# A change to a kernel

A Trainium2 kernel in Tile for eight cores. Each change is traced through the code before it is run; then its result is given, and at the end why.

## The inputs

From the reference program:

~~~python
D_MODEL = 1024
BATCH = 1
SEQ = 128
DEPTH = 2
DEC_BATCH = 1
DEC_SEQ = 128
PAST_LEN = 128
GRID_W = 64
N_MIXERS = 2
N_CONV_LAYERS = (DEPTH + 1) // 2
N_ATTN_LAYERS = DEPTH // 2
CONV_WIDTH = 31
CONV_PAD = CONV_WIDTH // 2
N_HEADS = 16
N_KV_HEADS = 4
HEAD_DIM = 64
GQA_GROUP = N_HEADS // N_KV_HEADS
ATTN_WIDTH = N_HEADS * HEAD_DIM
WINDOW = 128
BAND_BLOCK = WINDOW
ROPE_THETA = 10000.0
ROPE_PAIRS = HEAD_DIM // 4
N_EXPERTS = 64
N_EXPERT_GROUPS = 8
TOPK_GROUPS = 4
TOP_K = 8
D_EXPERT = 256
D_SHARED = 256
ROUTED_SCALE = 2.5
MOE_BLOCK = 128
NORM_EPS = 1e-6
N_ADA = 6
kernel_name = 'hybrid_conv_swa_moe_diffusion_step'
~~~

The reference program's inputs, by name, type and shape, before any split over the cores:

~~~text
x_prompt: bfloat16 [1, 128, 1024]
x_sample: bfloat16 [1, 128, 1024]
cache_k: bfloat16 [1, 1, 128, 4, 64]
cache_v: bfloat16 [1, 1, 128, 4, 64]
c: bfloat16 [1, 1024]
c_ctx: bfloat16 [1024]
ada_w: bfloat16 [2, 1024, 6144]
ada_b: bfloat16 [2, 6144]
norm_mix: bfloat16 [2, 1024]
norm_ffn: bfloat16 [2, 1024]
conv_w1: bfloat16 [1, 1024, 2048]
conv_b1: bfloat16 [1, 2048]
conv_dw: bfloat16 [1, 31, 1024]
conv_dw_b: bfloat16 [1, 1024]
conv_norm: bfloat16 [1, 1024]
conv_w2: bfloat16 [1, 1024, 1024]
conv_b2: bfloat16 [1, 1024]
attn_wqkv: bfloat16 [1, 1024, 1536]
attn_q_norm: bfloat16 [1, 64]
attn_k_norm: bfloat16 [1, 64]
attn_sink: bfloat16 [1, 16]
attn_wo: bfloat16 [1, 1024, 1024]
router_w: bfloat16 [2, 1024, 64]
router_bias: bfloat16 [2, 64]
exp_w_gate: bfloat16 [2, 64, 1024, 256]
exp_w_up: bfloat16 [2, 64, 1024, 256]
exp_w_down: bfloat16 [2, 64, 256, 1024]
sh_w_gate: bfloat16 [2, 1024, 256]
sh_w_up: bfloat16 [2, 1024, 256]
sh_w_down: bfloat16 [2, 256, 1024]
~~~

## The kernel

This version passes the check below.

~~~python
import numpy as np
import concourse.bass as bass
from concourse import mybir
from concourse.kernels.custom_comms.mesh import tile_mesh_allgather_device, tile_mesh_alltoall_device
BF = mybir.dt.bfloat16
F32 = mybir.dt.float32
ACT = mybir.ActivationFunctionType
ALU = mybir.AluOpType
AX = mybir.AxisListType
M8 = ("core_a", "core_b", "hbm")
G = [list(range(8))]
EPS = 1e-6
NE = 8
NPE = 21
DEPTH = 5
def input_shard_spec():
    return {
        "ada_w": (None, None, M8),
        "ada_b": (None, M8),
        "conv_dw": (None, None, M8),
        "conv_dw_b": (None, M8),
        "cache_k": (None, None, None, ("core_a", "core_b"), None),
        "cache_v": (None, None, None, ("core_a", "core_b"), None),
        "attn_sink": (None, M8),
        "exp_w_gate": (None, M8, None, None),
        "exp_w_up": (None, M8, None, None),
        "exp_w_down": (None, M8, None, None),
        "sh_w_gate": (None, None, M8),
        "sh_w_up": (None, None, M8),
        "sh_w_down": (None, M8, None),
    }
def _rope_tables():
    inv = 10000.0 ** (-np.arange(16, dtype=np.float32) / np.float32(16))
    t = np.arange(128)
    row, col = (t // 64).astype(np.float32), (t % 64).astype(np.float32)
    out = np.zeros((128, 2, 64), np.float32)
    for i, pos in enumerate((row, col)):
        ang = pos[:, None] * inv[None, :].astype(np.float32)
        c, s = np.cos(ang), np.sin(ang)
        o = 32 * i
        out[:, 0, o:o + 16] = c
        out[:, 0, o + 16:o + 32] = c
        out[:, 1, o:o + 16] = -s
        out[:, 1, o + 16:o + 32] = s
    return out.reshape(128, 128)
def _slot_tables():
    t = np.zeros((128, 192), np.float32)
    t[:, 0:64] = np.arange(64)
    t[:, 64:] = np.arange(128)[:, None] < np.arange(128)[None, :]
    return t
class Loader:
    def __init__(self, tc, depth):
        self.tc, self.depth, self.sent = tc, depth, []
    def __call__(self, out, in_):
        d = self.tc.nc.sync.dma_start(out=out, in_=in_)
        if len(self.sent) >= self.depth:
            self.tc.add_manual_dep(
                d.ins, self.sent[-self.depth].ins.name,
                mybir.DependencyInfo(mybir.DependencyClass.Sync, mybir.DependencyReason.DATA),
                reason="load depth")
        self.sent.append(d)
        return d
def kernel(tc, ins, outs):
    nc = tc.nc
    E = mybir.EngineType
    with (
        tc.sbuf_pool(name="const", bufs=1) as cp,
        tc.sbuf_pool(name="wk", bufs=1) as wk,
        tc.sbuf_pool(name="b2p", bufs=10) as b2p,
        tc.sbuf_pool(name="f4p", bufs=5) as f4p,
        tc.sbuf_pool(name="ew", bufs=8) as ewp,
        tc.sbuf_pool(name="hp", bufs=2) as hp,
        tc.psum_pool(name="accp", bufs=1) as accp,
        tc.psum_pool(name="bank", bufs=6) as bankp,
        tc.manual_schedule(engines={E.PE, E.DVE, E.Activation}),
    ):
        pid = nc.sync.partition_id()
        pidv = nc.vector.partition_id()
        pidp = nc.gpsimd.partition_id()
        load = Loader(tc, DEPTH)
        V, A_, P_, T = nc.vector, nc.scalar, nc.gpsimd, nc.tensor
        def bank(shape=(128, 512), dt=F32):
            return bankp.tile(list(shape), dt, name="bk")
        def f4():
            return f4p.tile([128, 8, 129], F32, name="f4")
        def b2():
            return b2p.tile([128, 8, 128], BF, name="b2")
        turns = [0, 0, 0]
        def turn(s):
            turns[s] ^= 1
            return f"x{s}{turns[s]}"
        def gather(s, out, in_):
            tile_mesh_allgather_device(tc, out, in_, "R p f -> S p R f", replica_groups=G, stream=turn(s))
        def kp(a):
            return a.rearrange("(k p) f -> p k f", p=128)
        def ew():
            return ewp.tile([128, 3, 2048], BF, name="ew")
        early = ew()[:].rearrange("p a b -> p (a b)")
        xt = early[:, 0:2048].rearrange("p (s f) -> p s f", s=2)
        dg = early[:, 2048:2048 + 31 * 128].rearrange("p (j f) -> p j f", j=31)
        r8 = lambda a: a.rearrange("(r c) -> r c", c=128)
        va = wk.tile([32, 128], BF, name="va")
        vb_ = wk.tile([96, 128], BF, name="vbb")
        V.memset(va[:], 0.0)
        V.memset(vb_[:], 0.0)
        aw = [ew()[:].rearrange("p a b -> p (a b)").rearrange("p (k f) -> p k f", k=8) for l in range(2)]
        awv = [kp(ins["ada_w"][l]) for l in range(2)]
        sy = nc.sync
        for q in range(4):
            sy.dma_start(out=aw[0][:, 2 * q:2 * q + 2], in_=awv[0][:, 2 * q:2 * q + 2])
            if q == 0:
                A_.dma_start(out=va[0:8], in_=r8(ins["c_ctx"][:]))
                A_.dma_start(out=va[8:16], in_=r8(ins["c"][0]))
                A_.dma_start(out=va[16:28], in_=ins["ada_b"].rearrange("l (r c) -> (l r) c", c=128))
        sy.dma_start(out=xt[:, 0], in_=ins["x_prompt"][0])
        sy.dma_start(out=xt[:, 1], in_=ins["x_sample"][0])
        P_.dma_start(out=vb_[43:59], in_=ins["norm_mix"].rearrange("l (r c) -> (l r) c", c=128))
        b1 = ins["conv_b1"][0].rearrange("(h r c) -> h r c", h=2, c=128)
        w1 = wk.tile([128, 8, 2, 128], BF, name="w1")
        w1v = ins["conv_w1"][0].rearrange("(k p) (h c) -> p k h c", p=128, h=2)
        for h in range(2):
            load(w1[:, :, 1 - h], w1v[:, :, 1 - h, bass.ds(pid * 128, 128)])
        P_.dma_start(out=vb_[0:31], in_=ins["conv_dw"][0])
        P_.dma_start(out=vb_[59:75], in_=ins["norm_ffn"].rearrange("l (r c) -> (l r) c", c=128))
        P_.dma_start(out=vb_[32:40], in_=r8(ins["conv_norm"][0]))
        sy.dma_start(out=vb_[31:32], in_=ins["conv_dw_b"][:, :])
        sy.dma_start(out=vb_[40:41], in_=r8(ins["conv_b2"][0])[bass.ds(pid, 1)])
        sy.dma_start(out=vb_[41:42], in_=b1[0, bass.ds(pid, 1)])
        sy.dma_start(out=vb_[42:43], in_=b1[1, bass.ds(pid, 1)])
        w2 = wk.tile([128, 8, 128], BF, name="w2")
        load(w2[:], kp(ins["conv_w2"][0])[:, :, bass.ds(pid * 128, 128)])
        for q in range(4):
            load(aw[1][:, 2 * q:2 * q + 2], awv[1][:, 2 * q:2 * q + 2])
        rw = [wk.tile([128, 8, 64], BF, name=f"rw{l}") for l in range(2)]
        shg = [wk.tile([128, 8, 64], BF, name=f"shg{l}") for l in range(2)]
        shd = [wk.tile([64, 1024], BF, name=f"shd{l}") for l in range(2)]
        def load_small(l):
            load(rw[l][:], kp(ins["router_w"][l]))
            load(shg[l][:, :, 0:32], kp(ins["sh_w_gate"][l]))
            load(shg[l][:, :, 32:64], kp(ins["sh_w_up"][l]))
            load(shd[l][32:64], ins["sh_w_down"][l])
        load_small(0)
        load_small(1)
        rb = wk.tile([128, 2, 64], BF, name="rb")
        load(rb[:], ins["router_bias"][:, :].partition_broadcast(128))
        wq = wk.tile([128, 8, 256], BF, name="wq")
        wqv = kp(ins["attn_wqkv"][0])
        load(wq[:, :, 0:128], wqv[:, :, bass.ds(pid * 128, 128)])
        kvh = pid // 2
        load(wq[:, :, 128:192], wqv[:, :, bass.ds(kvh * 64 + 1024, 64)])
        load(wq[:, :, 192:256], wqv[:, :, bass.ds(kvh * 64 + 1280, 64)])
        def load_experts(l):
            res = []
            for e in range(NE):
                w = ew()
                gu = w[:, 0:2].rearrange("p a b -> p (a b)").rearrange("p (k f) -> p k f", k=8)
                for q in range(4):
                    for i, nm in enumerate(("exp_w_gate", "exp_w_up")):
                        load(gu[:, 2 * q:2 * q + 2, 256 * i:256 * i + 256], kp(ins[nm][l, e])[:, 2 * q:2 * q + 2])
                d = w[:, 2].rearrange("p (k f) -> p k f", k=2)
                v = kp(ins["exp_w_down"][l, e])
                for q in range(2):
                    for h in range(2):
                        load(d[:, q, 512 * h:512 * h + 512], v[:, q, 512 * h:512 * h + 512])
                res.append(w)
            return res
        wo = wk.tile([128, 8, 128], BF, name="wo")
        load(wo[:], kp(ins["attn_wo"][0])[:, :, bass.ds(pid * 128, 128)])
        kc = wk.tile([128, 2, 64], BF, name="kc")
        vc = wk.tile([128, 64], BF, name="vc")
        for i in range(2):
            load(kc[:, i], ins["cache_k"][0, 0, :, 0])
        load(vc[:], ins["cache_v"][0, 0, :, 0])
        nw = wk.tile([128, 3, 64], BF, name="nw")
        load(nw[:, 0], ins["attn_q_norm"][0].partition_broadcast(128))
        load(nw[:, 1], ins["attn_q_norm"][0].partition_broadcast(128))
        load(nw[:, 2], ins["attn_k_norm"][0].partition_broadcast(128))
        snk = wk.tile([128, 2], BF, name="snk")
        load(snk[:], ins["attn_sink"][0].partition_broadcast(128))
        rope_d = nc.inline_tensor(_rope_tables(), name="rope_tab")
        rope = wk.tile([128, 2, 64], F32, name="rope")
        load(rope[:].rearrange("p a b -> p (a b)"), rope_d[:, :])
        tab_d = nc.inline_tensor(_slot_tables(), name="slot_tab")
        tab = wk.tile([128, 192], F32, name="tab")
        load(tab[:], tab_d[:, :])
        ex0 = load_experts(0)
        ident_f = cp.tile([128, 128], F32, name="ident_f")
        P_.memset(ident_f[:], 0.0)
        P_.affine_select(out=ident_f[:], in_=ident_f[:], compare_op=ALU.not_equal, fill=1.0, base=0,
                         pattern=[[-1, 128]], channel_multiplier=1)
        ident = cp.tile([128, 128], BF, name="ident")
        V.tensor_copy(ident[:], ident_f[:])
        tri = cp.tile([128, 128], BF, name="tri")
        ones = cp.tile([128, 128], BF, name="ones")
        V.memset(ones[:], 1.0)
        one = cp.tile([128, 1], BF, name="one")
        V.memset(one[:], 1.0)
        mhalf = cp.tile([128, 1], F32, name="mhalf")
        V.memset(mhalf[:], -0.5)
        upad = [wk.tile([128, 2, 158], BF, name=f"upad{s}") for s in range(2)]
        uf = [wk.tile([128, 158], F32, name=f"uf{s}") for s in range(2)]
        for s in range(2):
            V.memset(upad[s][:], 0.0)
            V.memset(uf[s][:], 0.0)
        vp = bank((128, 32), BF)
        T.transpose(vp[:], va[:], ident[0:32, 0:32])
        vec = cp.tile([128, 32], F32, name="vec")
        V.tensor_copy(vec[:], vp[:])
        sc32 = cp.tile([128, 16], F32, name="sc32")
        A_.activation(sc32[:], vec[:, 0:16], ACT.Silu)
        sc = cp.tile([128, 2, 16], BF, name="sc")
        V.tensor_copy(sc[:, 0], sc32[:])
        V.tensor_tensor(sc[:, 1], sc32[:], sc[:, 0], ALU.subtract)
        scv = sc[:].rearrange("p x (s k) -> p k x s", s=2)
        vec2 = cp.tile([128, 96], F32, name="vec2")
        def ada_own(l):
            ps = bank((128, 6, 4))
            for k in range(8):
                for j in range(6):
                    T.matmul(ps[:, j].rearrange("p (x s) -> p x s", x=2), aw[l][:, k, 128 * j:128 * j + 128], scv[:, k],
                             start=(k == 0 and j == 0), stop=(k == 7), skip_group_check=True)
            own = wk.tile([128, 6, 2], F32, name=f"adao{l}")
            V.tensor_tensor(own[:], ps[:, :, 0:2],
                            vec[:, 16 + 6 * l:22 + 6 * l].unsqueeze(2).to_broadcast([128, 6, 2]), ALU.add)
            V.tensor_tensor(own[:], own[:], ps[:, :, 2:4], ALU.add)
            al = cp.tile([128, 8, 12], F32, name=f"ada{l}")
            gather(2, al[:], own[:].rearrange("p j s -> p (j s)"))
            return al
        def ada_use(l, al):
            av = al[:].rearrange("p r (j s) -> p (r j) s", s=2)
            A = []
            sh = []
            for n, (shift, scale, gcol) in enumerate(((0, 1, 43 + 8 * l), (3, 4, 59 + 8 * l))):
                a = cp.tile([128, 8, 2], F32, name=f"A{l}{n}")
                V.scalar_tensor_tensor(a[:], av[:, 8 * scale:8 * scale + 8], 1.0,
                                       vec2[:, gcol:gcol + 8].unsqueeze(2).to_broadcast([128, 8, 2]), ALU.add, ALU.mult)
                A.append(a)
                st = cp.tile([128, 2, 8, 2], BF, name=f"sh{l}{n}")
                sh.append(st)
            mine = cp.tile([128, 6, 1, 2], F32, name=f"mine{l}")
            def rest():
                for n, shift in enumerate((0, 3)):
                    s_ = av[:, 8 * shift:8 * shift + 8]
                    V.tensor_copy(sh[n][:, 0], s_)
                    V.tensor_tensor(sh[n][:, 1], s_, sh[n][:, 0], ALU.subtract)
                V.tensor_copy(mine[:], av.rearrange("p (i r) s -> p i r s", r=8)[:, :, bass.ds(pidv, 1)])
            return (av, mine[:, :, 0], A, sh), rest
        def rstd_r(s, ssum):
            r = wk.tile([128, 1], F32, name=f"rstd{s}")
            V.tensor_scalar(r[:], ssum, 1.0 / 1024.0, EPS, ALU.mult, ALU.add)
            P_.tensor_tensor(r[:], r[:], mhalf[:], ALU.pow)
            return r
        def gathered_r(s, full):
            ssum = wk.tile([128, 1], F32, name=f"ssum{s}")
            V.tensor_reduce(ssum[:], full[:, :, 128], AX.X, ALU.add)
            return rstd_r(s, ssum[:])
        def r_bcast(s, r):
            ps = bank((128, 128))
            T.matmul(ps[:], r[:].to_broadcast([128, 128]), ident_f[:], start=True, stop=True)
            rs = wk.tile([128, 128], F32, name=f"rs{s}")
            A_.copy(rs[:], ps[:])
            return rs
        def exchange(s, own):
            sq = wk.tile([128, 128], BF, name=f"sqo{s}")
            A_.square(sq[:], own[:, 0:128])
            yield 0.5, 0.1
            ps = bank((128, 1))
            T.matmul(ps[:], sq[:], one[:], start=True, stop=True)
            V.tensor_copy(own[:, 128:129], ps[:])
            full = f4()
            gather(s, full[:], own[:])
            return full
        def scale_split(s, full, A):
            ya, hi, lo = f4(), b2(), b2()
            for q in range(4):
                sl = slice(2 * q, 2 * q + 2)
                V.tensor_tensor(ya[:, sl, 0:128], full[:, sl, 0:128], A[:, sl, s:s + 1].to_broadcast([128, 2, 128]), ALU.mult)
                A_.copy(hi[:, sl], ya[:, sl, 0:128])
                if q < 2:
                    P_.tensor_tensor(lo[:, sl], ya[:, sl, 0:128], hi[:, sl], ALU.subtract)
                yield 0, 0.35
            for q in range(2, 4):
                sl = slice(2 * q, 2 * q + 2)
                V.tensor_tensor(lo[:, sl], ya[:, sl, 0:128], hi[:, sl], ALU.subtract)
            return hi, lo
        def bcast_shift(sh, w, n, name):
            ps = bank((128, 2, n))
            for s in range(2):
                for x in range(2):
                    for d in range(8):
                        T.matmul(ps[:, s], sh[:, x, d, s:s + 1].to_broadcast([128, 128]), w[:, d],
                                 start=(x == 0 and d == 0), stop=(x == 1 and d == 7))
                    if n == 256:
                        yield 0, 0.9
            out = cp.tile([128, 2, n], F32, name=name)
            V.tensor_copy(out[:], ps[:])
            return out
        rwf = [wk.tile([128, 8, 64], F32, name=f"rwf{l}") for l in range(2)]
        rwf1 = rwf[1]
        def rw_f32(l, copy):
            copy(rwf[l][:], rw[l][:])
        def moe_pre(l, s, ada, full, shrw, box):
            av, mine, A, sh = ada
            def t(shape, name):
                return wk.tile(list(shape), F32, name=f"{name}{s}")
            r = gathered_r(s, full)
            ya = f4()
            for q in range(4):
                sl = slice(2 * q, 2 * q + 2)
                V.tensor_tensor(ya[:, sl, 0:128], full[:, sl, 0:128], A[1][:, sl, s:s + 1].to_broadcast([128, 2, 128]), ALU.mult)
            yield 0, 1.4
            rs = r_bcast(s, r)
            yield 0.3, 0.1
            lg = bank((128, 64))
            for d in range(8):
                T.matmul(lg[:], ya[:, d, 0:128], rwf[l][:, d], start=(d == 0), stop=(d == 7))
            th = t((128, 64), "th")
            V.scalar_tensor_tensor(th[:], lg[:], r[:], shrw[:, s], ALU.mult, ALU.add)
            A_.activation(th[:], th[:], ACT.Tanh, scale=0.5)
            yield 0.2, 1.0
            h = b2()
            def hpart(qs):
                for q in qs:
                    sl = slice(2 * q, 2 * q + 2)
                    V.tensor_mul(full[:, sl, 0:128], full[:, sl, 0:128], rs[:].unsqueeze(1).to_broadcast([128, 2, 128]))
                    for d in range(2 * q, 2 * q + 2):
                        A_.activation(h[:, d], full[:, d, 0:128], ACT.Identity, bias=av[:, 24 + d, s:s + 1], scale=A[1][:, d, s:s + 1])
            hpart((0,))
            scr = t((128, 64), "scr")
            V.tensor_scalar(scr[:], th[:], 0.5, 0.5, ALU.mult, ALU.add)
            ch = t((128, 64), "ch")
            V.tensor_tensor(ch[:], scr[:], rb[:, l], ALU.add)
            yield 0, 0.75
            hpart((1,))
            m8 = t((128, 8, 8), "m8")
            chg = ch[:].rearrange("p (g e) -> p g e", e=8)
            for q in range(8):
                V.max(m8[:, q], chg[:, q])
            yield 0, 0.75
            hpart((2,))
            gs = t((128, 8), "gs")
            V.tensor_tensor(gs[:], m8[:, :, 0], m8[:, :, 1], ALU.add)
            yield 0, 0.75
            hpart((3,))
            box["h"] = h
            g8 = t((128, 8), "g8")
            V.max(g8[:], gs[:])
            yield 0, 0.75
            gm = t((128, 8), "gm")
            V.tensor_scalar(gm[:], gs[:], g8[:, 3:4], -1e30, ALU.is_lt, ALU.mult)
            V.tensor_tensor(chg, chg, gm[:].unsqueeze(2).to_broadcast([128, 8, 8]), ALU.add)
            t8 = t((128, 8), "t8")
            W = t((128, 64), "W")
            den = t((128, 1), "den")
            V.max(t8[:], ch[:])
            yield 0.2, 0.5
            msk = t((128, 8), "msk")
            V.tensor_scalar(msk[:], ch[:, bass.ds(pidv * 8, 8)], t8[:, 7:8], None, ALU.is_ge)
            mb = wk.tile([128, 8], BF, name=f"mb{s}")
            V.tensor_copy(mb[:], msk[:])
            yield 0.1, 0.5
            cum = bank((128, 2, 8))
            T.matmul(cum[:, 0], tri[:], mb[:], start=True, stop=True)
            T.matmul(cum[:, 1], ones[:], mb[:], start=True, stop=True)
            rk = t((128, 8), "rk")
            V.tensor_scalar(rk[:], msk[:], -1e4, 1e4, ALU.mult, ALU.add)
            V.scalar_tensor_tensor(W[:], ch[:], t8[:, 7:8], scr[:], ALU.is_ge, ALU.mult, accum_out=den[:])
            V.tensor_tensor(rk[:], cum[:, 0], rk[:], ALU.add)
            box["cum"], box["rk"] = cum, rk
            S = wk.tile([128, 8, 64], BF, name=f"S{s}")
            V.tensor_tensor(S[:], tab[:, 0:64].unsqueeze(1).to_broadcast([128, 8, 64]), rk[:].unsqueeze(2).to_broadcast([128, 8, 64]), ALU.is_equal)
            box["S"] = S
            rd = t((128, 1), "rd")
            V.reciprocal(rd[:], den[:])
            wo_ = t((128, 8), "wown")
            V.tensor_scalar(wo_[:], W[:, bass.ds(pidv * 8, 8)], rd[:], 1.25, ALU.mult, ALU.mult)
            whl = wk.tile([128, 2, 8], BF, name=f"whl{s}")
            V.tensor_copy(whl[:, 0], wo_[:])
            V.tensor_tensor(whl[:, 1], wo_[:], whl[:, 0], ALU.subtract)
            box["whl"] = whl
            yield 0, 0.75
        def slots_of(s, S, whl):
            ST = wk.tile([128, 4, 128], BF, name=f"ST{s}")
            wsl = wk.tile([128, 4], F32, name=f"wsl{s}")
            Sf = S[:].rearrange("p e c -> p (e c)")
            tp = bank((128, 4, 128), BF)
            for p in range(4):
                T.transpose(tp[:, p], Sf[:, 128 * p:128 * p + 128], ident[:])
            A_.copy(ST[:], tp[:])
            ws = bank((128, 64))
            for p in range(4):
                T.matmul(ws[:, 16 * p:16 * p + 16], Sf[:, 128 * p:128 * p + 128], whl[:].rearrange("p x e -> p (x e)"), start=True, stop=True)
            wsc = wk.tile([128, 64], F32, name=f"wsc{s}")
            V.tensor_copy(wsc[:], ws[:])
            for h in range(2):
                V.tensor_tensor(wsl[64 * h:64 * h + 64], wsc[64 * h:64 * h + 64, h:64:18], wsc[64 * h:64 * h + 64, 8 + h:64:18], ALU.add)
            return ST, wsl
        def moe_sparse(l, s, box, experts, accs):
            while side.get("moe"):
                yield 0.2, 0
            side["moe"] = True
            h = box["h"]
            acc = accp.tile([128, 8, 128], F32, name="acc")
            accs.append(acc)
            hT = b2()
            for q in range(2):
                tp = bank((128, 4, 128), BF)
                for d in range(4):
                    T.transpose(tp[:, d], h[:, 4 * q + d], ident[:])
                (A_.copy if q else V.tensor_copy)(hT[:, 4 * q:4 * q + 4], tp[:])
            yield 0, 0.6
            sp = bank((64, 128))
            for d in range(8):
                T.matmul(sp[:], shg[l][:, d], h[:, d], start=(d == 0), stop=(d == 7))
            sh_s = wk.tile([64, 2, 128], F32, name=f"sh_s{s}")
            A_.activation(sh_s[32:64, 0], sp[0:32], ACT.Tanh, scale=0.5)
            A_.mul(sh_s[32:64, 1], sp[0:32], 0.5)
            sh_h = wk.tile([64, 128], BF, name=f"sh_h{s}")
            V.scalar_tensor_tensor(sh_s[32:64, 0], sh_s[32:64, 0], 1.0, sh_s[32:64, 1], ALU.add, ALU.mult)
            V.tensor_tensor(sh_h[32:64], sp[32:64], sh_s[32:64, 0], ALU.mult)
            yield 0, 0.6
            yield from moe_round(l, s, hT, box["S"], box["whl"], acc, experts, sh_h)
        def moe_round(l, s, hT, S, whl, acc, experts, sh_h):
            Sf = S[:].rearrange("p e c -> p (e c)")
            def pick(p):
                xg = b2()
                for q in range(2):
                    ps = bank((128, 4, 128))
                    for d in range(4):
                        T.matmul(ps[:, d], hT[:, 4 * q + d], Sf[:, 128 * p:128 * p + 128], start=True, stop=True)
                    (A_.copy if q else V.tensor_copy)(xg[:, 4 * q:4 * q + 4], ps[:])
                return xg
            def gate_up(p, gu, xg, ds):
                for d in ds:
                    for h in range(2):
                        w = experts[2 * p + h][:, 0:2].rearrange("p a b -> p (a b)").rearrange("p (k f) -> p k f", k=8)
                        T.matmul(gu[64 * h:64 * h + 64], xg[:, d, 64 * h:64 * h + 64], w[:, d], start=(d == 0), stop=(d == 7))
            def act(p, gu):
                sg = hp.tile([128, 256], F32, name="sg")
                A_.activation(sg[:], gu[:, 0:256], ACT.Tanh, scale=0.5)
                V.scalar_tensor_tensor(sg[:], sg[:], 1.0, gu[:, 0:256], ALU.add, ALU.mult)
                hh = hp.tile([128, 2, 128], BF, name="hh")
                V.scalar_tensor_tensor(hh[:].rearrange("p f c -> p (f c)"), gu[:, 256:512], wsl[:, p:p + 1], sg[:], ALU.mult, ALU.mult)
                return hh
            def flip(hh):
                tp = bank((128, 2, 128), BF)
                for f in range(2):
                    T.transpose(tp[:, f], hh[:, f], ident[:])
                hT_ = hp.tile([128, 2, 128], BF, name="hT_")
                A_.copy(hT_[:], tp[:])
                return hT_
            def down(p, hT_):
                y = b2()
                yf = y[:].rearrange("p a b -> p (a b)")
                for dh in range(2):
                    ps = bank((128, 512))
                    for f in range(2):
                        for h in range(2):
                            wd = experts[2 * p + h][:, 2].rearrange("p (k f) -> p k f", k=2)
                            T.matmul(ps[64 * h:64 * h + 64], hT_[:, f, 64 * h:64 * h + 64], wd[:, f, 512 * dh:512 * dh + 512],
                                     start=(f == 0), stop=(f == 1))
                    (A_.copy if dh else V.tensor_copy)(yf[:, 512 * dh:512 * dh + 512], ps[:])
                return y
            def combine(p, y):
                for d in range(8):
                    T.matmul(acc[:, d], y[:, d], ST[:, p], start=False, stop=(p == 3), skip_group_check=True)
            xg = pick(0)
            yield 0, 0.7
            ST, wsl = slots_of(s, S, whl)
            yield 0.2, 0.4
            gu = bank((128, 512))
            gate_up(0, gu, xg, range(4))
            yield 0, 1.0
            for d in range(8):
                T.matmul(acc[:, d], shd[l][32:64, 128 * d:128 * d + 128], sh_h[32:64], start=(d % 4 == 0), stop=False,
                         skip_group_check=True)
            xg1 = pick(1)
            gate_up(0, gu, xg, range(4, 8))
            hh = act(0, gu)
            yield 0, 1.8
            y = None
            for p in range(4):
                if p < 3:
                    gu = bank((128, 512))
                    gate_up(p + 1, gu, xg1, range(4))
                    yield 0, 1.05
                hT_ = flip(hh)
                if p < 3:
                    xg1_ = xg1
                    if p < 2:
                        xg1 = pick(p + 2)
                    gate_up(p + 1, gu, xg1_, range(4, 8))
                    hh = act(p + 1, gu)
                    yield 0, 1.6
                if y is not None:
                    combine(p - 1, y)
                y = down(p, hT_)
                yield 0, 1.6
            combine(3, y)
            yield 0.1, 0.5
        def moe_post(s, acc, mine, own):
            pt = b2()
            V.tensor_copy(pt[:, 0:4], acc[:, 0:4])
            A_.copy(pt[:, 4:8], acc[:, 4:8])
            rx = b2()
            tile_mesh_alltoall_device(tc, rx[:], pt[:], replica_groups=G, stream=turn(s))
            side["moe"] = False
            yield 3.2, 0.4
            rp = bank((128, 128))
            for q in range(8):
                T.matmul(rp[:], ident[:], rx[:, q], start=(q == 0), stop=(q == 7))
            V.scalar_tensor_tensor(own[:, 0:128], rp[:], mine[:, 5, s:s + 1], own[:, 0:128], ALU.mult, ALU.add)
        al0 = ada_own(0)
        own = [cp.tile([128, 129], F32, name=f"own{s}") for s in range(2)]
        y0, rr0 = [], []
        for s in range(2):
            xsq = b2()
            xss = wk.tile([128, 1], F32, name=f"xss{s}")
            A_.activation(xsq[:].rearrange("p a b -> p (a b)"), xt[:, s], ACT.Square, accum_out=xss[:])
            y = f4()
            xp = bank((128, 8, 128), BF)
            for d in range(8):
                T.transpose(xp[:, d], xt[:, s, 128 * d:128 * d + 128], ident[:])
            V.tensor_copy(y[:, 0:4, 0:128], xp[:, 0:4])
            A_.copy(y[:, 4:8, 0:128], xp[:, 4:8])
            rr0.append(rstd_r(s, xss[:]))
            y0.append(y)
        vp2 = bank((128, 96), BF)
        T.transpose(vp2[:], vb_[:], ident[0:96, 0:96])
        V.tensor_copy(vec2[:], vp2[:])
        rs0 = [r_bcast(s, rr0[s]) for s in range(2)]
        for j in range(NPE):
            if j % 3 == 2:
                A_.activation(dg[:, j], ident[:], ACT.Copy, scale=vec2[:, j:j + 1])
            else:
                V.tensor_scalar(dg[:, j], ident[:], vec2[:, j:j + 1], None, ALU.mult)
        ada0, rest0 = ada_use(0, al0)
        av0, mine0, A0, sh0 = ada0
        cb = wk.tile([128, 2, 2], F32, name="cb")
        for s in range(2):
            P_.tensor_copy(own[s][:, 0:128].unsqueeze(1), y0[s][:, bass.ds(pidp, 1), 0:128])
        def mix_residual(s, mine, mp):
            V.scalar_tensor_tensor(own[s][:, 0:128], mp[:], mine[:, 2, s:s + 1], own[s][:, 0:128], ALU.mult, ALU.add)
        gb = [wk.tile([128, 1], F32, name=f"gb{s}") for s in range(2)]
        side = {}
        def conv_layer(s):
            hi, lo = yield from scale_split(s, y0[s], A0[0])
            yield 0.3, 0.7
            up_ = bank((128, 2, 128))
            def part(src_, x, half, ks):
                for k in ks:
                    T.matmul(up_[:, half], w1[:, k, half], src_[:, k], start=(x == 0 and k == 0 and half == 1),
                             stop=(x == 1 and k == 7), skip_group_check=True)
            part(hi, 0, 1, range(8))
            part(hi, 0, 0, range(8))
            part(lo, 1, 1, range(8))
            part(lo, 1, 0, range(8))
            yield 0, 1.7
            if s == 0:
                rest0()
                bp = bank((128, 2, 4))
                for half in range(2):
                    for k in range(8):
                        T.matmul(bp[:, half].rearrange("p (x s) -> p x s", x=2), w1[:, k, half], sh0[0][:, :, k],
                                 start=(k == 0), stop=(k == 7))
                V.tensor_tensor(cb[:], bp[:, :, 0:2], vec2[:, 41:43].unsqueeze(2).to_broadcast([128, 2, 2]), ALU.add)
                V.tensor_tensor(cb[:], cb[:], bp[:, :, 2:4], ALU.add)
                V.tensor_scalar(cb[:], cb[:], 0.5, None, ALU.mult)
            yield 0.3, 0.1
            gt = hp.tile([128, 256], F32, name="sg")[:].rearrange("p (a b) -> p a b", a=2)
            V.tensor_tensor(gt[:, 1], up_[:, 1], rs0[s][:], ALU.mult)
            A_.activation(gt[:, 1], gt[:, 1], ACT.Tanh, bias=cb[:, 1, s:s + 1], scale=0.5)
            V.scalar_tensor_tensor(gt[:, 0], up_[:, 0], 0.5, rs0[s][:], ALU.mult, ALU.mult)
            V.tensor_scalar(gt[:, 0], gt[:, 0], cb[:, 0, s:s + 1], None, ALU.add)
            yield 0.4, 0.5
            u = uf[s][:, 15:143]
            V.scalar_tensor_tensor(u, gt[:, 1], 1.0, gt[:, 0], ALU.add, ALU.mult)
            V.tensor_copy(upad[s][:, 0, 15:143], u)
            V.tensor_tensor(upad[s][:, 1, 15:143], u, upad[s][:, 0, 15:143], ALU.subtract)
            cps = bank((128, 128))
            dwo = wk.tile([128, 129], F32, name=f"dwo{s}")
            dc = wk.tile([128, 128], F32, name=f"dc{s}")
            pe = [(x, j) for x in range(2) for j in range(NPE)]
            dv = list(range(NPE, 31))
            n = 4
            for i in range(n):
                for x, j in pe[len(pe) * i // n:len(pe) * (i + 1) // n]:
                    T.matmul(cps[:], dg[:, j], upad[s][:, x, j:j + 128], start=(x == 0 and j == 0), stop=(x == 1 and j == NPE - 1))
                for j in dv[len(dv) * i // n:len(dv) * (i + 1) // n]:
                    if j == NPE:
                        V.tensor_scalar(dc[:], uf[s][:, j:j + 128], vec2[:, j:j + 1], vec2[:, 31:32], ALU.mult, ALU.add)
                    else:
                        V.scalar_tensor_tensor(dc[:], uf[s][:, j:j + 128], vec2[:, j:j + 1], dc[:], ALU.mult, ALU.add)
                yield 0, 0.9
            V.tensor_tensor(dwo[:, 0:128], cps[:], dc[:], ALU.add)
            yield 0.2, 0.2
            dwa = yield from exchange(s, dwo)
            V.tensor_scalar(gb[s][:], mine0[:, 2, s:s + 1], vec2[:, 40:41], None, ALU.mult)
            V.tensor_scalar(own[s][:, 0:128], own[s][:, 0:128], gb[s][:], None, ALU.add)
            if s == 0:
                rw_f32(0, V.tensor_copy)
                A_.copy(tri[:], tab[:, 64:192])
                side["shrw0"] = yield from bcast_shift(sh0[1], rw[0], 64, "shrw0")
            yield 3.2, 0.4
            r = gathered_r(s, dwa)
            yield 0.9, 0.1
            rs = r_bcast(s, r)
            yield 0.4, 0.1
            sv, hi, lo = f4(), b2(), b2()
            for q in range(4):
                sl = slice(2 * q, 2 * q + 2)
                V.tensor_mul(sv[:, sl, 0:128], dwa[:, sl, 0:128], rs[:].unsqueeze(1).to_broadcast([128, 2, 128]))
                for d in range(2 * q, 2 * q + 2):
                    A_.activation(sv[:, d, 0:128], sv[:, d, 0:128], ACT.Silu, scale=vec2[:, 32 + d:33 + d])
                yield 0, 0.5
                (A_.copy if q % 2 else V.tensor_copy)(hi[:, sl], sv[:, sl, 0:128])
                (P_ if q % 2 == 0 else V).tensor_tensor(lo[:, sl], sv[:, sl, 0:128], hi[:, sl], ALU.subtract)
            yield 0.4, 0.3
            mp = bank((128, 128))
            for x, src_ in enumerate((hi, lo)):
                for k in range(8):
                    T.matmul(mp[:], w2[:, k], src_[:, k], start=(x == 0 and k == 0), stop=(x == 1 and k == 7))
            yield 0.3, 0.9
            mix_residual(s, mine0, mp)
            full = yield from exchange(s, own[s])
            yield 3.6, 0.1
            yield from moe_pre(0, s, ada0, full, side["shrw0"], pre0[s])
        def layer1_params():
            al1 = ada_own(1)
            yield 4.0, 1.4
            ada1, rest1 = ada_use(1, al1)
            rest1()
            yield 0.3, 0.6
            shq = yield from bcast_shift(ada1[3][0], wq, 256, "shq")
            yield 0.5, 0.3
            side["shrw1"] = yield from bcast_shift(ada1[3][1], rw[1], 64, "shrw1")
            yield 0, 1.0
            snkf = wk.tile([128, 2], F32, name="snkf")
            V.tensor_copy(snkf[:], snk[:])
            kcT = wk.tile([128, 128], F32, name="kcT")
            tc_ = bank((128, 128), BF)
            T.transpose(tc_[:], kc[:].rearrange("p a d -> p (a d)"), ident[:])
            V.tensor_copy(kcT[:], tc_[:])
            side["snkf"], side["kcT"], side["shq"], side["ada1"] = snkf, kcT, shq, ada1
            yield 0, 0.3
        def attention(s, full):
            while "ada1" not in side:
                yield 0.3, 0
            mine1, A1, shq, snkf, kcT = side["ada1"][1], side["ada1"][2], side["shq"], side["snkf"], side["kcT"]
            nwf = nw[:].rearrange("p h d -> p (h d)")
            def t(shape, name, dt=F32):
                big = {"pb": [128, 2, 256], "pT": [128, 2, 2, 128], "oo": [128, 256]}.get(name, list(shape))
                ap = wk.tile(big, dt, name=f"at_{name}")
                return ap[tuple(slice(0, d) for d in shape)]
            r = gathered_r(s, full)
            hi, lo = yield from scale_split(s, full, A1[0])
            yield 0.3, 0.7
            qp = bank((128, 256))
            for x, src_ in enumerate((hi, lo)):
                for k in range(8):
                    T.matmul(qp[:], src_[:, k], wq[:, k], start=(x == 0 and k == 0), stop=(x == 1 and k == 7))
            qkv = t((128, 256), "qkv")
            V.scalar_tensor_tensor(qkv[:], qp[:], r[:], shq[:, s], ALU.mult, ALU.add)
            sq = t((128, 192), "asq")
            A_.square(sq[:], qkv[:, 0:192])
            qw = t((128, 192), "qw")
            V.tensor_tensor(qw[:], qkv[:, 0:192], nwf, ALU.mult)
            ss = t((128, 3), "ass")
            V.tensor_reduce(ss[:], sq[:].rearrange("p (h d) -> p h d", h=3), AX.X, ALU.add)
            V.tensor_scalar(ss[:], ss[:], 1.0 / 64.0, EPS, ALU.mult, ALU.add)
            P_.tensor_tensor(ss[:], ss[:], mhalf[:].to_broadcast([128, 3]), ALU.pow)
            vb = t((128, 64), "vb", BF)
            A_.copy(vb[:], qkv[:, 192:256])
            qkb = t((128, 256), "qkb")
            ssb = ss[:].unsqueeze(2).to_broadcast([128, 3, 64])
            h3 = lambda a: a.rearrange("p (h d) -> p h d", h=3)
            if s == 0:
                V.tensor_tensor(h3(qkb[:, 0:192]), h3(qw[:]), ssb, ALU.mult)
            else:
                t1 = t((128, 192), "t1")
                t2 = t((128, 192), "t2")
                V.tensor_tensor(h3(t1[:]), h3(qw[:]), rope[:, 0].unsqueeze(1).to_broadcast([128, 3, 64]), ALU.mult)
                qs = qw[:].rearrange("p (h g two d) -> p h g two d", h=3, two=2, d=16)
                ts = t2[:].rearrange("p (h g two d) -> p h g two d", h=3, two=2, d=16)
                rs_ = rope[:, 1].rearrange("p (g two d) -> p g two d", two=2, d=16)
                for two in range(2):
                    for g_ in range(2):
                        V.tensor_tensor(ts[:, :, g_, two], qs[:, :, g_, 1 - two],
                                        rs_[:, g_, two].unsqueeze(1).to_broadcast([128, 3, 16]), ALU.mult)
                V.tensor_tensor(t1[:], t1[:], t2[:], ALU.add)
                V.tensor_tensor(h3(qkb[:, 0:192]), h3(t1[:]), ssb, ALU.mult)
            A_.copy(qkb[:, 192:256], qkb[:, 128:192])
            yield 2.2 + 0.6 * s, 1.2
            qkT = t((128, 2, 128), "qkT")
            tp = bank((128, 2, 128))
            for i in range(2):
                T.transpose(tp[:, i], qkb[:, 128 * i:128 * i + 128], ident_f[:])
            V.tensor_copy(qkT[:], tp[:])
            yield 0.6, 0.2
            n = 128 * (s + 1)
            pb = t((128, 2, n), "pb", BF)
            mx = t((128, 2), "mx")
            nm = t((128, 2), "nm")
            den = t((128, 2), "aden")
            es = t((128, 2), "es")
            p32 = f4()[:].rearrange("p a b -> p (a b)")[:, 0:2 * n].rearrange("p (a b) -> p a b", a=2)
            sp = [bank((128, n)) for hh in range(2)]
            for hh in range(2):
                rr = slice(64 * hh, 64 * hh + 64)
                T.matmul(sp[hh][:, 0:128], qkT[rr, 0], qkT[rr, 1], start=True, stop=True)
                if s == 1:
                    T.matmul(sp[hh][:, 128:256], qkT[rr, 0], kcT[rr], start=True, stop=True)
            for hh in range(2):
                V.tensor_reduce(mx[:, hh:hh + 1], sp[hh][:], AX.X, ALU.max)
            V.scalar_tensor_tensor(mx[:], mx[:], 0.125, snkf[:], ALU.mult, ALU.max)
            V.tensor_scalar(nm[:], mx[:], -1.0, None, ALU.mult)
            for hh in range(2):
                A_.activation(p32[:, hh], sp[hh][:], ACT.Exp, bias=nm[:, hh:hh + 1], scale=0.125, accum_out=den[:, hh:hh + 1])
            for hh in range(2):
                A_.activation(es[:, hh:hh + 1], snkf[:, hh:hh + 1], ACT.Exp, bias=nm[:, hh:hh + 1])
            V.tensor_tensor(es[:], es[:], den[:], ALU.add)
            V.reciprocal(es[:], es[:])
            V.tensor_tensor(pb[:], p32, es[:].unsqueeze(2).to_broadcast([128, 2, n]), ALU.mult)
            yield 2.8, 0.4
            m = s + 1
            pT_ps = bank((128, 2, m, 128), BF)
            for hh in range(2):
                for i in range(m):
                    T.transpose(pT_ps[:, hh, i], pb[:, hh, 128 * i:128 * i + 128], ident[:])
            pT = t((128, 2, m, 128), "pT", BF)
            V.tensor_copy(pT[:], pT_ps[:])
            yield 0.5, 0.2
            op = bank((128, 128))
            for hh in range(2):
                rr = slice(64 * hh, 64 * hh + 64)
                T.matmul(op[rr], vb[:], pT[:, hh, 0], start=True, stop=(s == 0))
                if s == 1:
                    T.matmul(op[rr], vc[:], pT[:, hh, 1], start=False, stop=True)
            w = 256 if s == 0 else 128
            oo = t((128, w), "oo", BF)
            if s == 0:
                A_.copy(oo[:, 128:192], qkb[:, 128:192])
                A_.copy(oo[:, 192:256], vb[:])
            V.tensor_copy(oo[:, 0:128], op[:])
            oa = t((128, 8, w), "oa", BF) if s == 0 else b2()
            gather(s, oa[:], oo[:])
            yield 3.6, 0.2
            if s == 0:
                side["oa"] = oa
            mp = bank((128, 128))
            for k in range(8):
                T.matmul(mp[:], wo[:, k], oa[:, k, 0:128], start=(k == 0), stop=(k == 7))
            mix_residual(s, mine1, mp)
            return (yield from exchange(s, own[s]))
        def chain(s, acc):
            if s == 0:
                A_.copy(rwf1[:], rw[1][:])
            yield from moe_post(s, acc, mine0, own[s])
            full = yield from exchange(s, own[s])
            yield 3.6, 0.1
            full = yield from attention(s, full)
            yield 3.6, 0.1
            yield from moe_pre(1, s, side["ada1"], full, side["shrw1"], pre1[s])
        def final(s, acc):
            yield from moe_post(s, acc, side["ada1"][1], own[s])
            yield 0.4, 0.4
            tp = bank((128, 128))
            T.transpose(tp[:], own[s][:, 0:128], ident_f[:])
            ob = wk.tile([128, 128], BF, name=f"ob{s}")
            V.tensor_copy(ob[:], tp[:])
            oall = b2()
            gather(s, oall[:], ob[:])
            yield 4.0, 0.2
            nc.sync.dma_start(out=outs[s][0], in_=oall[:].rearrange("p r f -> p (r f)"))
        def run(programs, t):
            live = [[start, g] for start, g in programs]
            while live:
                for one in live:
                    if one[0] <= t:
                        break
                else:
                    t = min(ready for ready, g in live)
                    continue
                try:
                    w, c = next(one[1])
                except StopIteration:
                    live.remove(one)
                    continue
                t += c
                one[0] = t + w
        pre0, pre1 = [{}, {}], [{}, {}]
        acc0, acc1 = [[], []], [[], []]
        experts = {0: ex0}
        def stream(s):
            yield from conv_layer(s)
            yield from moe_sparse(0, s, pre0[s], ex0, acc0[s])
            if s == 1:
                experts[1] = load_experts(1)
            yield from chain(s, acc0[s][0])
            while 1 not in experts:
                yield 0.3, 0
            yield from moe_sparse(1, s, pre1[s], experts[1], acc1[s])
            yield from final(s, acc1[s][0])
        run([(25.0, stream(0)), (25.0, stream(1)), (45.0, layer1_params())], 25.0)
        oa = side["oa"]
        nc.sync.dma_start(out=outs[2][0, 0], in_=oa[:, 0:8:2, 128:192])
        nc.sync.dma_start(out=outs[3][0, 0], in_=oa[:, 0:8:2, 192:256])
~~~

## The check

Each version is built for the chip and then run in the instruction-level simulator with its race detector on. The run must end, and the outputs must be finite and agree with the reference within bounds. A version can fail by a data race, a semaphore race, a deadlock, NaN or inf, wrong values, a read of memory that it has not written, or a refusal by the build. The simulator fills memory that was never written with NaN and refuses most reads of bytes that still belong to an earlier tile. Tile gives a tile its slot at its first write; tiles of one tag take their slots in the order in which the code first writes them, while other ready work may be reordered; a deadlock over slots is found when the kernel is built.

## Change 1, to the kernel above

~~~diff
--- before.py
+++ after.py
@@ -66,7 +66,7 @@
     with (
         tc.sbuf_pool(name="const", bufs=1) as cp,
         tc.sbuf_pool(name="wk", bufs=1) as wk,
-        tc.sbuf_pool(name="b2p", bufs=10) as b2p,
+        tc.sbuf_pool(name="b2p", bufs=9) as b2p,
         tc.sbuf_pool(name="f4p", bufs=5) as f4p,
         tc.sbuf_pool(name="ew", bufs=8) as ewp,
         tc.sbuf_pool(name="hp", bufs=2) as hp,
@@ -396,9 +396,9 @@
                 V.tensor_tensor(wsl[64 * h:64 * h + 64], wsc[64 * h:64 * h + 64, h:64:18], wsc[64 * h:64 * h + 64, 8 + h:64:18], ALU.add)
             return ST, wsl
         def moe_sparse(l, s, box, experts, accs):
-            while side.get("moe"):
+            prio[s] = 1
+            while side.get("moe", 0) != 2 * l + s:
                 yield 0.2, 0
-            side["moe"] = True
             h = box["h"]
             acc = accp.tile([128, 8, 128], F32, name="acc")
             accs.append(acc)
@@ -500,11 +500,12 @@
             yield 0.1, 0.5
         def moe_post(s, acc, mine, own):
             pt = b2()
+            prio[s] = 0
             V.tensor_copy(pt[:, 0:4], acc[:, 0:4])
             A_.copy(pt[:, 4:8], acc[:, 4:8])
             rx = b2()
             tile_mesh_alltoall_device(tc, rx[:], pt[:], replica_groups=G, stream=turn(s))
-            side["moe"] = False
+            side["moe"] = side.get("moe", 0) + 1
             yield 3.2, 0.4
             rp = bank((128, 128))
             for q in range(8):
@@ -543,6 +544,7 @@
             V.scalar_tensor_tensor(own[s][:, 0:128], mp[:], mine[:, 2, s:s + 1], own[s][:, 0:128], ALU.mult, ALU.add)
         gb = [wk.tile([128, 1], F32, name=f"gb{s}") for s in range(2)]
         side = {}
+        prio = [0, 0, 2]
         def conv_layer(s):
             hi, lo = yield from scale_split(s, y0[s], A0[0])
             yield 0.3, 0.7
@@ -650,7 +652,7 @@
             nwf = nw[:].rearrange("p h d -> p (h d)")
             def t(shape, name, dt=F32):
                 big = {"pb": [128, 2, 256], "pT": [128, 2, 2, 128], "oo": [128, 256]}.get(name, list(shape))
-                ap = wk.tile(big, dt, name=f"at_{name}")
+                ap = wk.tile(big, dt, name=f"at_{name}" + ("" if name in ("qkv", "asq", "qw", "t1", "t2") else str(s)))
                 return ap[tuple(slice(0, d) for d in shape)]
             r = gathered_r(s, full)
             hi, lo = yield from scale_split(s, full, A1[0])
@@ -773,16 +775,15 @@
             yield 4.0, 0.2
             nc.sync.dma_start(out=outs[s][0], in_=oall[:].rearrange("p r f -> p (r f)"))
         def run(programs, t):
-            live = [[start, g] for start, g in programs]
+            live = [[start, n, g] for n, (start, g) in enumerate(programs)]
             while live:
-                for one in live:
-                    if one[0] <= t:
-                        break
-                else:
-                    t = min(ready for ready, g in live)
+                ready = [one for one in live if one[0] <= t]
+                if not ready:
+                    t = min(one[0] for one in live)
                     continue
+                one = min(ready, key=lambda one: (prio[one[1]], one[1]))
                 try:
-                    w, c = next(one[1])
+                    w, c = next(one[2])
                 except StopIteration:
                     live.remove(one)
                     continue
~~~

### Trace

1. The diff, hunk by hunk.
 - `b2p` drops from 10 to 9 slots of [128,8,128] bf16, 2048 bytes a partition each.
 - `moe_sparse` sets `prio[s] = 1` and waits for `side.get("moe", 0) == 2 * l + s`; the boolean is gone. It guards `acc` (2 PSUM banks, one slot).
 - `moe_post` sets `prio[s] = 0` and adds one to the counter.
 - `prio = [0, 0, 2]` is created beside `side`.
 - In `attention`, all tags but `qkv`, `asq`, `qw`, `t1`, `t2` gain the suffix `s`.
 - `run` picks the ready program with the least `(prio, n)` instead of the first in the list.

2. Names. `moe_sparse` and `moe_post` refer to `prio` by closure, and it is bound before `run` draws from any generator. `one` inside `run` is local, so `one[:]` in `exchange` is still the bf16 tile. Entries are now `[start, n, g]`; `next(one[2])` and `one[0] = t + w` match. This closes.

3. The counter. The gate values are 0 for (l0,s0), 1 for (l0,s1), 2 for (l1,s0), 3 for (l1,s1). Each `moe_post` adds one after `A_.copy(pt[:, 4:8], acc[:, 4:8])`. Can the fixed order block itself? Stream 1 needs 1, which stream 0's `chain` supplies without waiting for stream 1. Stream 0 in layer 1 needs `experts[1]`, set by stream 1 just after its layer-0 rounds, and count 2, set by stream 1's next `moe_post`. Stream 1 then needs 3, from `final(0)`. Every wait has a supplier that does not need the waiter. A waiting program yields 0.2 or 0.3 of wait, so lower-priority programs get turns, `layer1_params` included.

4. `acc` has one slot. The next tile's first write, the `shd` matmul with `start=(d % 4 == 0)`, follows in code both copies of the previous `acc`. The first write waits for the slot's release, which needs only accesses that stand earlier in code; PE, DVE and ACT each keep code order, so that wait closes no cycle. No overlap.

5. Does `b2p` with 9 slots deadlock? Live tiles in code order, per stream:
 - `scale_split` or the second half of `conv_layer`: `hi`, `lo`, so 2.
 - `moe_pre`: `h`, 1.
 - `moe_round`: `hT`, `xg`, `xg1` is 3; at p=1, `pick(3)` makes `hT`, xg2, y0, xg3, so 4; later `combine(p - 1, y)` comes before `y = down(p, hT_)`, leaving 2; at p=3 only `y`.
 - `moe_post`: `pt` and `rx`, 2. `attention(1)`: `oa`, 1. `final`: `oall`, 1.

 The gate allows one stream in the rounds, so the worst is 4 + 2 = 6. `layer1_params` takes none. Nine slots suffice.

6. The other pools under the new order. `f4p`: at most 2 per stream (`full` with `ya`, `dwa` with `sv`), 4 of 5. `bank`: a stream needs at most 2 (`up_` with `bp`, `gu` with a pick bank, `sp` pair), `layer1_params` 1, so 5 of 6. `sg` has 2 slots: two conv `gt`, or one `gt` and one `act` tile. `hh` and `hT_` serve the one stream in its rounds.

7. `ew` is sharper: `early`, `aw[0]`, `aw[1]` and `ex0` make 11 tiles on 8 slots. `ex0[6]` and `ex0[7]` get slots only when `early` (holding `dg`) and `aw[1]` are released. Could stream 0's `gate_up(3)` come on PE before stream 1's conv matmuls or `ada_own(1)`? Running the clock by hand: stream 0 ends its split at 26.4 and its four conv steps at 34.4; it waits on its gather until 40.9. Stream 1 uses the gaps: its conv starts at 39.0 and, after stream 0's 0.1 step, ends at 42.7. Stream 0's four 0.5 steps run from 43.2 to 45.2, then 0.3 to 45.5 with a wait until 45.9. Stream 1's exchange step ends at 45.6 with a wait until 46.1. At 45.6 only program 2 is ready, so `ada_own(1)` runs there. Stream 0 begins `moe_pre` only near 52.8. Both releases are in code well before `gate_up(3)`. The worry closes.

8. `load_experts(1)` runs after stream 1's layer-0 rounds; the counter puts stream 0's before them, so all reads of `ex0` are already in code.

9. Shared values. `cb` is written by stream 0 at about 29.2 and read by stream 1 after 38.1. `shrw0`, `rwf[0]` and `tri` are written at about 37.7, before any `moe_pre`. `rwf1` is written at the start of `chain(0)`; stream 1 reads it only after its own layer-0 rounds, which need count 1. `ada1` is set last in `layer1_params`, after `shrw1`, `shq` and `kcT`.

10. Attention tags. The five still shared are written and read between `yield 0.3, 0.7` and `yield 2.2 + 0.6 * s, 1.2`, with no yield inside. So one stream's last read precedes the other's first write in code. `vb`, `qkb`, `pT`, `oo` live across yields and now have separate storage. `at_oa0` exists for s=0 only; `side["oa"]` still names it for the final DMAs.

11. Space, bytes a partition, small tiles rounded to 32. Pools: `ew` 98304, `f4p` 20640, `b2p` 18432, `hp` 4096: 141472. `cp`: 7552. `wk` without attention: 45600. Attention: shared 4096; per stream vb 128, ass 32, qkb 1024, qkT 1024, pb 1024, four small 128, pT 1024, oo 512 = 4896, twice 9792; oa 4096: 17984. Sum 212608. The Trainium skill's SBUF page gives 224 − 16, about 208 KiB. It fits by about 200 bytes; before it was 209760. The collective helpers' own storage is not printed, so any SBUF in them stays open.

12. Forecast. No race, bad read or slot cycle follows from the printed lines. The riskiest change is the new service order on `ew` slots, closed by `ada_own(1)` running at 45.6 and the conv matmuls ending at 42.7. The remaining doubt is the thin space margin. A pass is expected.

Verdict before the run: it passes the check (chance of passing: 77 in 100).

### Result

The version passed the check.

## Why change 1 passed

A near version deadlocked:

~~~text
concourse.bass_interp.DeadlockException: Deadlock detected!
Tile at_vb_2127 (needed by I-2128, InstTensorCopy from kernel.py::675) is waiting for a slot of tag 'at_vb' (without tag= or offset=, a tile's tag is its name) of pool 'wk' (bufs=1); all of that tag's slots are held by at_vb_2022.
Tile at_qkb_2129 (needed by I-2138, InstTensorTensor from kernel.py::693) is waiting for a slot of tag 'at_qkb' (without tag= or offset=, a tile's tag is its name) of pool 'wk' (bufs=1); all of that tag's slots are held by at_qkb_2024.
If the tiles on a line above must be live at the same time, raise bufs= for their tag or give some of them another tag.
[cut]
~~~

From that version to this one:

~~~diff
--- before.py
+++ after.py
@@ -67,5 +67,5 @@
         tc.sbuf_pool(name="const", bufs=1) as cp,
         tc.sbuf_pool(name="wk", bufs=1) as wk,
-        tc.sbuf_pool(name="b2p", bufs=10) as b2p,
+        tc.sbuf_pool(name="b2p", bufs=9) as b2p,
         tc.sbuf_pool(name="f4p", bufs=5) as f4p,
         tc.sbuf_pool(name="ew", bufs=8) as ewp,
@@ -653,5 +653,5 @@
             def t(shape, name, dt=F32):
                 big = {"pb": [128, 2, 256], "pT": [128, 2, 2, 128], "oo": [128, 256]}.get(name, list(shape))
-                ap = wk.tile(big, dt, name=f"at_{name}")
+                ap = wk.tile(big, dt, name=f"at_{name}" + ("" if name in ("qkv", "asq", "qw", "t1", "t2") else str(s)))
                 return ap[tuple(slice(0, d) for d in shape)]
             r = gathered_r(s, full)
~~~

The new order, set by `prio` and the counted gate together, makes the two streams' attention code interleave at yields, and that is where the change could most easily have broken. `vb` is written by `A_.copy(vb[:], qkv[:, 192:256])` before `yield 2.2 + 0.6 * s, 1.2` and last read by `T.matmul(op[rr], vb[:], ...)` and, for stream 0, `A_.copy(oo[:, 192:256], vb[:])`, four yields after that write. `qkb` likewise is read by the transposes after that yield. With one slot per tag in `wk`, a second stream that writes its `vb` in between waits for a slot whose release needs a read standing later in code on an engine held to code order: a cycle.

The near version shows this: `at_vb_2127` and `at_qkb_2129` wait on slots held by `at_vb_2022` and `at_qkb_2024`. The line `name=f"at_{name}" + ("" if name in ("qkv", "asq", "qw", "t1", "t2") else str(s))` gives each stream its own slot. The five names left shared are written and read with no yield between, so their uses never interleave. Before the change, `run` took the first ready program in list order; that timing kept the two attention stretches apart, likely, though no line forced it. The rule comes from the code and the message. `b2p` at 9 slots gives back 2048 of the 4896 bytes a partition that the new names add; by the count of step 11, ten slots would need 214656 of about 212,800.

On a chip. No chip run of this version is shown, and a pass in the simulator leaves that open.

The trace in hindsight. The forecast was right. Step 10 decided it: tiles that live across yields got separate names, the five shared ones do not cross a yield. It is wrong about `oo`, whose writes and whose only read, `gather(s, oa[:], oo[:])`, stand between two yields; `qkT` and `pb`, which it leaves out, do cross one.

Step 5 holds: its peak of 4 in the rounds recounts as `hT`, xg2, y0, xg3, and its 2 for the other stream holds for `hi`, `lo` and for `pt`, `rx`.

Step 11's attention sum recounts to 17984 and its growth to 2848 net of the removed 2048-byte slot. The result settles its open doubt about space, and the slot order of step 7. Step 7's clock is the one that `run` itself keeps from the yield costs, so the code order that it gives is exact; step 11 left the helpers' unprinted storage out of its sum.

To carry over. When the order in which generator programs emit code changes, check each single-slot tag for a tile that is written before a yield and read after it while another program can write the same tag.
